# A change to a kernel

A Trainium2 kernel in raw Bass. Each change is traced through the code before it is run; then its result is given, and at the end why.

## The inputs

From the reference program:

~~~python
D_MODEL = 1024
BATCH = 1
SEQ = 256
DEPTH = 2
N_A = DEPTH // 2
N_B = DEPTH - N_A
CONV_W = 3
N_HEADS = 8
HEAD_DIM = D_MODEL // N_HEADS
BLOCK = 256
TOPK = 3
Q_CHUNK = 32
ROT_DIM = HEAD_DIM // 4
ROPE_THETA = 500000.0
MEM_LEN = 256
MEM_HEADS = 4
MEM_HEAD_DIM = D_MODEL // MEM_HEADS
D_FF = ((8 * D_MODEL + 3 * 256 - 1) // (3 * 256)) * 256
EPS = 1e-6
DEPTH_2 = 1
DN_HEADS = 8
DN_HEAD_DIM = 128
DN_WIDTH = DN_HEADS * DN_HEAD_DIM
CONV_K = 5
CHUNK = 64
MLA_HEADS = 8
Q_LORA = 512
KV_LORA = 256
NOPE_DIM = 128
ROPE_DIM = 64
V_DIM = 128
QK_DIM = NOPE_DIM + ROPE_DIM
MLA_WIDTH = MLA_HEADS * V_DIM
ROPE_THETA_2 = 10000.0
Q_BLOCK = 128
N_EXPERTS = 16
CAPACITY_FACTOR = 2
D_EXPERT = 1024
N_BRANCHES = 2
N_MOD = 6
IN_SPLITS = (3 * DN_WIDTH,
             DN_WIDTH,
             2 * DN_HEADS,
             2 * DN_HEADS,
             Q_LORA,
             KV_LORA,
             ROPE_DIM,
             N_BRANCHES * D_MODEL)
N_IN = sum(IN_SPLITS)
def setup_inputs(seed=0):
    out = dict(first_inputs(seed))
    for name, value in second_inputs(seed + 1).items():
        if name != "x":
            out[name + "_2"] = value
    return out
def setup_inputs(seed=0):
    import zlib
    import numpy as np
    out = dict(_drawn_inputs(seed))
    spreads = {}
    factors = {'norm_mem': 8.0,
     'norm_memkv': 8.0,
     'norm_ffn': 3.278,
     'norm_final': 2.714,
     'kv_norm': 8.0,
     'b_mod_2': 4.165,
     'g_mix_2': 5.612,
     'a_log_2': 2.745,
     'dn_o_gain_2': 8.0,
     'q_gain_2': 8.0,
     'w_uq_2': 3.131,
     'kv_gain_2': 8.0,
     'g_ffn_2': 5.005}
    for name, (base, spread) in spreads.items():
        noise = np.random.default_rng([zlib.crc32(name.encode()), seed]).standard_normal(out[name].shape)
        drawn = base * np.exp(spread * noise) if base else spread * noise
        out[name] = __import__('jax').numpy.asarray(drawn.astype(out[name].dtype))
    for name, factor in factors.items():
        out[name] = (out[name] * factor).astype(out[name].dtype)
    return out
~~~

## The kernel

This version passes the check below. Parts that the changes do not touch are left out, as marked.

~~~python
import math
import concourse.bass as bass
import numpy as np
from concourse import mybir
ALU = mybir.AluOpType
ACT = mybir.ActivationFunctionType
F32 = mybir.dt.float32
F32R = mybir.dt.float32r
I32 = mybir.dt.int32
AX_X = mybir.AxisListType.X
P = 128
EPS = 1e-6
RING = 4
# ... lines 14 to 17 left out
SEQ = 256
D = 1024
KT = D // P
TT = SEQ // P
D_FF = 2816
FT = D_FF // P
ROT = 32
# ... lines 25 to 29 left out
ROPE_2 = 64
# ... lines 31 to 42 left out
    def do(self, fn, *after):
        self.n += 1
        def run(e):
            for sem, value in after:
                e.wait_ge(sem, value)
            fn(e).then_inc(self.sem, 1)
        self.ops.append(run)
        return (self.sem, self.n)
# ... lines 51 to 54 left out
        self.e, self.sem, self.base, self.k = e, sem, base, 0
# ... lines 56 to 59 left out
    def link_but_one(self, ins, last=False):
# ... lines 61 to 64 left out
def build(nc, A, out):
    sbuf_at = {}
    top = [0]
    def place(name, shape, dt, offset=None):
        size = 4 * int(np.prod(shape[1:]))
        if offset is None:
            offset = top[0]
            top[0] += (size + 31) // 32 * 32
        sbuf_at[name] = offset
        return nc.alloc_sbuf_tensor_at(name, list(shape), dt, offset=BASE + offset)
    BASE = (nc.sbuf_base + 63) // 64 * 64
    S = {n: nc.alloc_semaphore(n) for n in (
# ... lines 77 to 79 left out
    raw_in = [nc.alloc_semaphore(f"raw_in{s}") for s in range(RING)]
# ... lines 81 to 86 left out
    G = bank[:4]
    X = bank[4:]
    raw = [place(f"w_raw{s}", [P, CHUNK_W], F32) for s in range(RING)]
    whi = [place(f"w_hi{s}", [P, CHUNK_W], F32R) for s in range(RING)]
    wlo = [place(f"w_lo{s}", [P, CHUNK_W], F32R, offset=sbuf_at[f"w_raw{s}"]) for s in range(RING)]
    side = [place(f"w_mod{s}", [P, 2, D], F32) for s in range(RING)]
    ident = place("ident", [P, P], F32)
    ones = place("ones", [P, P], F32)
    vcol = place("vcol", [P, 256], F32)
    small = place("small", [P, 192], F32)
# ... lines 97 to 112 stand in the diff
        evac_a = 4
        evac_v = 4
        tiles = None
        bank = 0
    st = Stream()
    def all_used():
        return (S["chunk_used"], RING + st.n)
    def act_evacs():
        return (S["act_evac"], st.evac_a)
# ... lines 122 to 124 left out
    def finish(rows_done):
        stored = nc.alloc_semaphore("stored")
        waits = [all_used(), dve_evacs(), act_evacs(), (S["pool_done"], pool.n)]
# ... lines 128 to 153 left out
    def halves(parts):
        if len(parts) == 2:
            return parts
# ... lines 157 to 163 stand in the diff
        def run(e):
# ... lines 165 to 172 left out
            if beside:
                for c in range(n):
                    one(c, c % RING)
            else:
                loop(e, n, one)
# ... lines 178 to 183 stand in the diff
    def lo_split(e, m, slot):
        e.wait_ge(S["hi_ready"], m + 1)
        e.wait_ge(S["chunk_used"], m + 1)
        w = width_of(m)
        e.tensor_tensor(wlo[slot][:, 0:w], raw[slot][:, 0:w], whi[slot][:, 0:w].bitcast(F32),
# ... lines 189 to 192 left out
    def gemm(n, source, pe_chunk, act_chunk=None, dve_chunk=None, ready=(), act_ready=(),
             dve_ready=(), follow=AHEAD, act_links=0, dve_links=0, banks_of=None, width=CHUNK_W,
             bank0=None, beside=None):
        base = st.n
# ... lines 197 to 201 left out
        st.bank = (b0 + n) % RING
        by_dve = dve_chunk is not None and banks_of != "act"
        evac, e0 = (S["dve_evac"], ev) if by_dve else (S["act_evac"], ea)
        free = [list(bank_free[(b0 + c) % RING]) for c in range(RING)]
        for c in range(max(0, n - RING), n):
            bank_free[(b0 + c) % RING] = [(evac, e0 + c + 1)]
        def run_pe(e):
            for sem, value in ready:
# ... lines 210 to 232 left out
        def runner(split, chunk, waits, sem, evbase, links, chain):
            def run(e):
                def one(c, u):
                    splits(e, c, u, split)
                    if chunk is not None:
# ... lines 238 to 242 left out
                        chunk(e, c, (u + b0) % RING, ch).then_inc(sem, 1)
# ... lines 244 to 260 left out
    def chunk_in_parts(source, parts, bk=None, act_chunk=None, dve_chunk=None, act_ready=(), dve_ready=(), dve_links=0, by_dve=False, split_at=0):
        base, ea, ev, slot = st.n, st.evac_a, st.evac_v, st.n % RING
# ... lines 263 to 267 left out
        st.bank = (bk + 1) % RING
        free = list(bank_free[bk])
# ... lines 270 to 283 left out
        def run_act(e):
# ... lines 285 to 287 left out
            act_chunk(e, 0, bk, None).then_inc(S["act_evac"], 1)
# ... lines 289 to 312 left out
    def cols(W, width=256, first=0):
        K = W.shape[0]
        v = W.rearrange("(k p) n -> p k n", p=P)
        k = K // P
        def source(c, slot):
            return [(slot[:, 0:k * width].rearrange("p (k n) -> p k n", k=k),
                     v[:, :, bass.ds(c * width + first, width)])]
        return source
    def fm_chunk(bh, bl, width=256, kts=KT):
        def chunk(e, c, u, slot):
            for f in range(width // P):
                dst = G[u][:, f * SEQ:(f + 1) * SEQ]
                for k in range(kts):
                    if f == 0:
                        wait_tile(e, k)
                    lo, hi_ = k * width + f * P, k * width + (f + 1) * P
                    e.matmul(dst, whi[slot][:, lo:hi_], bh[:, k, :], start=(k == 0), stop=False)
                    e.matmul(dst, whi[slot][:, lo:hi_], bl[:, k, :], start=False, stop=False)
                    ins = e.matmul(dst, wlo[slot][:, lo:hi_], bh[:, k, :], start=False,
                                   stop=(k == kts - 1))
            return ins
        return chunk
    def tm_chunk(bh, bl, width=256, kts=KT):
        def chunk(e, c, u, slot):
            for t in range(TT):
                dst = G[u][:, t * width:(t + 1) * width]
                for k in range(kts):
                    if t == 0:
                        wait_tile(e, k)
                    xs = slice(t * P, (t + 1) * P)
                    w0, w1 = whi[slot][:, k * width:(k + 1) * width], wlo[slot][:, k * width:(k + 1) * width]
                    e.matmul(dst, bh[:, k, xs], w0, start=(k == 0), stop=False)
                    e.matmul(dst, bh[:, k, xs], w1, start=False, stop=False)
                    ins = e.matmul(dst, bl[:, k, xs], w0, start=False, stop=(k == kts - 1))
            return ins
# ... lines 348 to 369 left out
    def tm_pairs(bh, bl, pairs, width=256):
# ... lines 371 to 380 left out
    def copy_fm(dst):
        flat = dst.rearrange("p k t -> p (k t)")
        return lambda e, c, u, ch: e.activation(flat[:, bass.ds(c * BANK, BANK)], G[u][:, :], ACT.Copy)
    def copy_tm(dst, width=256, first=0):
# ... lines 385 to 387 left out
    def add_tm(dst, width=256):
        def chunk(e, c, u, ch):
            d = dst[:, :, bass.ds(c * width, width)]
            return e.tensor_tensor(d, d, G[u][:, :].rearrange("p (t n) -> p t n", t=TT), ALU.add)
# ... lines 392 to 396 left out
    for n_, k_ in VROWS:
# ... lines 398 to 404 left out
    misc = nc.alloc_semaphore("vectors_in")
# ... lines 406 to 415 stand in the diff
    act.raw(lambda e: e.dma_start(vrow[0:16, 0, :], A["norm_mix"].rearrange("a (k p) -> (a k) p", p=P)).then_inc(mix_in, 16))
    def load_vectors(e):
        for n_, k_ in VROWS[1:]:
# ... lines 419 to 424 left out
        for j, v_ in enumerate((A["b_mod_2"][:, 3 * D:4 * D], A["b_mod_2"][:, 4 * D:5 * D], A["g_ffn_2"])):
# ... lines 426 to 449 stand in the diff
    act.do(lambda e: e.activation(small[:, 160:161], neg_half[:, 0:1], ACT.Square), t_nh)
    for n_ in range(4):
        dve.raw(lambda e, n_=n_: e.memset(small[:, 179 + n_:180 + n_], 0.0).then_inc(S["act_evac"], 1))
        dve.raw(lambda e, n_=n_: e.memset(small[:, 168 + n_:169 + n_], 0.0).then_inc(S["dve_evac"], 1))
        dve.raw(lambda e, n_=n_: e.memset(small[:, 172 + n_:173 + n_], 0.0).then_inc(S["lo_ready"], 1))
    xfree = {0: None, 1: None, 2: None, 3: None}
# ... lines 456 to 458 left out
    def rstd_rows(src, ready, width, half=None, by_act=False):
# ... lines 460 to 462 left out
        a_ = dve.do(lambda e: e.tensor_tensor_reduce(
            out=xn[:, 0, 0:width], in0=src[:, 0, :], in1=src[:, 0, :], scale=1.0, scalar=0.0,
            op0=ALU.mult, op1=ALU.add, accum_out=ss[:, 0:1]), *ready)
# ... lines 466 to 478 left out
    def norm_rows(src, ready, half=None, by_act=False):
        rs, t = rstd_rows(src, ready, D, half, by_act)
        t0 = dve.do(lambda e: e.tensor_scalar(xn[:, 0, :], src[:, 0, :], rs[:, 0:1], None, ALU.mult), t)
# ... lines 482 to 496 left out
    def split_features(toks, gain, bias, free, also=(), into=None, behind=None, whole=None):
# ... lines 498 to 530 left out
    def norm_to_features(src, ready, gain, bias, free, vector=None, whole=None):
# ... lines 532 to 535 left out
        return split_features(turn_rows(xn, rows), gain, bias, free, whole=whole)
    def attention(heads, kts, scale, score, v, pbuf, ptbuf, ready, causal=None, free=(), vector=None, beside=None):
# ... lines 538 to 607 left out
        tp = softmax(0, ts)
# ... lines 609 to 625 left out
        xfree[0] = xfree[1] = t_soft[heads - 1]
        return tl
    xn_rope = place("xn_rope", [P, KT, SEQ], F32, offset=sbuf_at["xn"])
# ... lines 629 to 632 left out
    pb0 = place("pb0", [P, TT, SEQ], F32, offset=F0 + 32832)
    pb1 = place("pb1", [P, TT, SEQ], F32, offset=F0 + 34880)
    ptb = place("ptb", [P, 2, SEQ], F32, offset=F0 + 38976)
# ... lines 636 to 652 left out
    mod_used = nc.alloc_semaphore("mod_used")
    side_in = [nc.alloc_semaphore(f"mod_in{s}") for s in range(RING)]
# ... lines 655 to 658 left out
        n_ = MOD_ORDER.index(v_)
        def load(e):
            if n_:
                e.wait_ge(mod_used, 4 * (n_ - 1) + j + 1)
            e.dma_start(side[j][:, :, :], A["w_mod_2"][0].rearrange("(k p) n -> p k n", p=P)
                        [:, 2 * j:2 * j + 2, v_ * D:(v_ + 1) * D]).then_inc(side_in[j], 16)
        return load
    def modulate(v_, j):
        n_ = MOD_ORDER.index(v_)
        free = list(bank_free[3]) + [t_cw] if j == 0 else []
# ... lines 669 to 687 left out
    mem_in = nc.alloc_semaphore("mem_in")
# ... lines 689 to 691 left out
    for t_ in range(TT):
# ... lines 693 to 701 left out
    th = split_features(turned, lambda k: col("norm_mix", k), None, [t_gain])
# ... lines 703 to 720 left out
    gemm(4, cols(W), fm_chunk(h_hi, h_lo), act_chunk=copy_bc(0), ready=[th])
# ... lines 722 to 727 left out
    pairs = vpair[:, :].rearrange("r (p h) -> r h p", h=2)
# ... lines 729 to 733 left out
    for j, dst in enumerate((bpair[:, 0:8], bpair[:, 8:16], xgain)):
        dve.do(lambda e, j=j, dst=dst: e.tensor_copy(dst.rearrange("p (c h) -> p c h", h=2), by_pair[:, j, :, :]))
# ... lines 736 to 739 left out
    gemm(4, cols(W, first=D), fm_chunk(h_hi, h_lo), act_chunk=copy_bc(4))
    t_bc = act_evacs()
    def conv_chunk(e, c, u, ch):
        k0 = 2 * c
# ... lines 744 to 764 left out
    gemm(4, cols(W, first=2 * D), fm_chunk(h_hi, h_lo), dve_chunk=conv_chunk, dve_links=9,
         dve_ready=[t_bc, t_z0, t_vcol])
    t_conv_out = dve_evacs()
# ... lines 768 to 774 stand in the diff
    def mem_attention(l, features, into, key, vector):
        W = A["mem_w_kv"][l]
# ... lines 777 to 780 left out
        else:
            gemm(1, cols(W, first=D + 512), tm_chunk(*features), act_chunk=copy_tm(vv, first=512), act_ready=[x_ready],
                 beside={0: mod_load(4, 0)})
# ... lines 784 to 794 left out
        to = attention(4, 2, 256 ** -0.5, score, vv, (pb0, pb1), ptb, [act_evacs(), dve_evacs()], free=[all_used()],
                       vector=vector)
# ... lines 797 to 818 left out
        gemm(FT, source, fm_chunk(h_hi, h_lo), act_chunk=act_silu, dve_chunk=dve_gate, dve_links=2,
             ready=[tx], act_ready=[tx], dve_ready=[tx])
# ... lines 821 to 837 left out
    down_bank = nc.alloc_semaphore("down_bank")
# ... lines 839 to 842 left out
        free = [list(w) for w in bank_free]
        all_gated = dve_evacs()
        def chunk(e, c, u, slot):
            if c == 1:
                e.wait_ge(*all_gated)
            last = c == n - 1
            for kb in ([(kk, b) for b in DOWN_BANKS for kk in range(2)] if last else
                       [(kk, b) for kk in range(2) for b in DOWN_BANKS]):
                kk, b = kb
                if c == 0 and kk == 0:
                    for w in free[b]:
                        e.wait_ge(*w)
                k = 2 * c + kk
                for t_ in (b // 2,):
                    for hf in (b % 2,):
                        dst = G[2 * t_ + hf][:, :]
                        w0 = whi[slot][:, kk * D + hf * BANK:kk * D + (hf + 1) * BANK]
                        w1 = wlo[slot][:, kk * D + hf * BANK:kk * D + (hf + 1) * BANK]
                        xh, xl = a_hi[:, k, t_ * P:(t_ + 1) * P], a_lo[:, k, t_ * P:(t_ + 1) * P]
                        e.matmul(dst, xh, w0, start=(k == 0), stop=False)
                        e.matmul(dst, xh, w1, start=False, stop=False)
                        ins = e.matmul(dst, xl, w0, start=False, stop=(k == 2 * n - 1))
                if last and kk == 1 and b != DOWN_BANKS[-1]:
                    ins.then_inc(down_bank, 1)
            return ins
# ... lines 868 to 871 left out
    def gemm_straight(n, source, chunk, beside, held=0):
        base = st.n
        load_chunks(n, source, base, beside)
        def run_pe(e):
            for c in range(n):
                e.wait_ge(S["hi_ready"], base + c + 1)
                e.wait_ge(S["lo_ready"], RING + base + c + 1)
                chunk(e, c, c % RING, (base + c) % RING).then_inc(S["chunk_used"], 1)
# ... lines 880 to 887 left out
    def rope_fm(buf, tiles, tab, swap, rows, ready, tmp, first=0, between=None):
        n = (tiles + 1) // 2
        f = buf[0:rows, :, :].rearrange("p k t -> p (k t)")
        tf = tmp[0:rows, :, :].rearrange("p k t -> p (k t)")
        for j in range(n):
            kk = min(2, tiles - 2 * j)
            b = (first + j) % 4
            w = list(ready) + ([xfree[b]] if xfree[b] else [])
            cs = slice(j * BANK, j * BANK + kk * SEQ)
            tp = pe.do(lambda e, b=b, cs=cs, kk=kk: e.matmul(X[b][0:rows, 0:kk * SEQ], swap[:, :], f[:, cs],
                                                             start=True, stop=True), *w, t_swap)
            td = dve.do(lambda e, b=b, cs=cs, kk=kk: e.tensor_tensor(
                tf[:, cs].rearrange("p (k t) -> p k t", k=kk),
                X[b][0:rows, 0:kk * SEQ].rearrange("p (k t) -> p k t", k=kk),
                tab[:, 1:2, :].broadcast_to((rows, kk, SEQ)), ALU.mult), tp, t_rope, *ready)
            xfree[b] = td
            if between and j in between:
                between[j]()
        b3 = buf[0:rows, 0:tiles, :]
        t = dve.do(lambda e: e.tensor_tensor(b3, b3, tab[:, 0:1, :].broadcast_to((rows, tiles, SEQ)), ALU.mult), td, tp)
        return dve.do(lambda e: e.tensor_tensor(b3, b3, tmp[0:rows, 0:tiles, :], ALU.add), t)
    mem_attention(0, h2, (h_hi, h_lo), lambda k: kT[:, k, :], 1)
    tx, tx1, _ = ffn(0)
# ... lines 911 to 914 left out
    th = split_features(turned, lambda k: col("kv_norm", k), None, [all_used()])
# ... lines 916 to 923 left out
    for _ in v_first:
# ... lines 925 to 930 left out
    t_q = act_evacs()
# ... lines 932 to 941 left out
    for _ in k_first:
        pass
    for _ in keys2_part(1):
        pass
    def memory_parts():
        yield from keys2_part(2, bk=1)
        yield from keys2_part(3, bk=2)
        yield from values2_part(0, bk=0)
        yield from values2_part(1, bk=1)
# ... lines 951 to 953 left out
    to = attention(8, 1, 128 ** -0.5, score1, vv, (pb0, pb1), ptb, [t_q, t1, t_causal],
                   causal=causal, free=[all_used()], vector=0, beside={h: lambda: next(memory_side) for h in range(8)})
    gemm(4, cols(A["moba_w_o"][0]), tm_chunk(a_hi, a_lo), dve_chunk=add_tm(x), ready=[to])
    mem_attention(1, (h_hi, h_lo), h2, lambda k: keys2[k // 6][:, k % 6, :], 4)
    A0 = sbuf_at["a_hi"]
# ... lines 959 to 964 left out
    dtb = place("dtb", [P, 2, 16], F32, offset=KEEP + 128)
# ... lines 966 to 968 left out
    gt_in, gfin_in = nc.alloc_semaphore("gt_in"), nc.alloc_semaphore("gfin_in")
    def load_late(e):
        for w in mem_done:
            e.wait_ge(*w)
        for j, v_ in enumerate((2, 5)):
            e.dma_start(gtb[:, j, :], A["b_mod_2"][:, v_ * D:(v_ + 1) * D].broadcast_to((P, D))).then_inc(gt_in, 16)
        e.dma_start(gfin[:, :], A["norm_final"].rearrange("(a d) -> a d", a=1).broadcast_to((P, D))).then_inc(gfin_in, 16)
        for j, nm in enumerate(("a_log_2", "dt_bias_2")):
            e.dma_start(dtb[:, j, :], A[nm].rearrange("a b c -> a (b c)").broadcast_to((P, 16))).then_inc(gfin_in, 16)
    act.raw(load_late)
    def modulation_prepare():
        after = [all_used(), dve_evacs()]
        row = t_mod["row"]
        t0 = dve.do(lambda e: e.memset(mexp[:, :], 0.0), *after)
# ... lines 983 to 1010 left out
        xfree[0] = t
# ... lines 1012 to 1038 left out
    C_Z, C_B, C_CQ, C_CKV, C_KR, C_G = 3072, 4096, 4128, 4640, 4896, 4960
# ... lines 1040 to 1043 left out
    t_roots = pool.do(lambda e: e.tensor_tensor(roots[:, 2:4], vq[:, 2:4], neg_half[:, 0:2], ALU.pow), t, t_nh)
    t_root1 = pool.do(lambda e: e.tensor_tensor(roots[:, 0:2], vq[:, 0:2], neg_half[:, 0:2], ALU.pow), t_roots)
    t0 = dve.do(lambda e: e.tensor_scalar(nrow[:, 0, :], xn[:, 0, :], roots[:, 2:3], None, ALU.mult), t_roots)
    t1 = act.do(lambda e: e.activation(nrow[:, 1, :], xn[:, 1, :], ACT.Copy, scale=roots[:, 3:4]), t_roots)
    turned = turn_rows(nrow, [t0, t1])
    th = split_features(turned, lambda k: mcol[:, 1, k:k + 1], lambda k: mcol[:, 0, k:k + 1], [all_used()], also=[tcol])
    dve.raw(lambda e, m=st.n + AHEAD - 1: lo_split(e, m, m % RING))
    for t_ in range(TT):
        t_x0 = dve.do(lambda e, t_=t_: e.tensor_scalar(x[:, t_, :], xn[:, t_, :], roots[:, t_:t_ + 1], None, ALU.mult), t_root1, th)
    Win = A["w_in_2"][0]
    S0 = sbuf_at["w_mod0"]
    qn = place("qn", [P, 8, SEQ], F32, offset=F0 + 8192)
    kn = place("kn", [P, 8, SEQ], F32, offset=F0 + 16384)
# ... lines 1057 to 1064 stand in the diff
    ga = place("ga", [P, TT, D], F32, offset=S0 + 8256)
    zs = place("zs", [P, TT, D], F32, offset=S0 + 20544)
# ... lines 1067 to 1093 left out
    blk = place("blk", [P, P], F32, offset=KEEP + 1056)
# ... lines 1095 to 1102 left out
    conv_silu = nc.alloc_semaphore("conv_silu")
    class Conv:
# ... lines 1105 to 1117 left out
        def chunk(self, c, in_parts=False):
            if c == 0:
                for b in range(2):
                    for o_ in (0, SEQ + 2):
                        self.tz = dve.do(lambda e, b=b, o_=o_: e.memset(pad[:, b, :, o_:o_ + 2], 0.0), *self.free)
            self.padded[c] = (S["act_evac"], st.evac_a + 1)
            self.turned[c] = (S["dve_evac"], st.evac_v + 1)
            if c:
                Conv.silus += 1
                self.silu[c - 1] = (conv_silu, Conv.silus)
            def act_pad(e, c_, u, ch):
                if c:
                    self.silu_of(e, c - 1)
                if c >= 2:
                    e.wait_ge(*self.turned[c - 2])
                return e.activation(pad[:, c % 2, :, 2:2 + SEQ], G[u][:, :].rearrange("p (k t) -> p k t", k=2), ACT.Copy)
            def dve_conv(e, c_, u, ch):
                e.wait_ge(*self.padded[c])
                if c >= 2:
                    e.wait_ge(*self.silu[c - 2])
                for w in range(CONV2):
                    for f in range(2):
                        k = (c // 2) * 8 + self.h0 + (c % 2) * 2 + f
                        y = cy[:, c % 2, f, :]
                        src = pad[:, c % 2, f, w:w + SEQ]
                        ins = (e.tensor_scalar(y, src, w5col(w, k), None, ALU.mult) if w == 0 else
                               e.scalar_tensor_tensor(out=y, in0=src, scalar=w5col(w, k), in1=y, op0=ALU.mult, op1=ALU.add))
                        if (w, f) != (CONV2 - 1, 1):
                            ch.link_but_one(ins, last=(w == CONV2 - 1))
                return ins
            if in_parts:
                return chunk_in_parts(self.source(c), [fm_part(h_hi, h_lo, f) for f in range(2)], act_chunk=act_pad,
                                      dve_chunk=dve_conv, dve_links=9, dve_ready=[self.tz])
            gemm(1, self.source(c), fm_chunk(h_hi, h_lo), act_chunk=act_pad, dve_chunk=dve_conv, dve_links=9, banks_of="act",
                 act_ready=[self.tz, *self.free] if c == 0 else [], dve_ready=[self.tz])
# ... lines 1153 to 1157 left out
    def z_part(c, bk=None, pieces=2):
        return chunk_in_parts(cols(Win, first=C_Z + c * 256), [tm_part(h_hi, h_lo, t_, ks_) for t_ in range(TT) for ks_ in np.array_split(range(KT), pieces // 2)],
                              act_chunk=lambda e, c_, u, ch: e.activation(
# ... lines 1161 to 1198 stand in the diff
        t3 = dve.do(lambda e, j=j: e.reciprocal(rl[:, j, :], rl[:, j, :]), t3)
        for k in range(k0, k1):
            g_ = col("q_gain_2", k) if j == 0 else col("kv_gain_2", k - 4)
            t4 = dve.do(lambda e, j=j, k=k, g_=g_: e.scalar_tensor_tensor(
# ... lines 1203 to 1231 stand in the diff
            dst = G[u][:, hh * SEQ:(hh + 1) * SEQ]
            for k in range(2):
                a_ = k * BANK + hh * 256
                w0, w1 = whi[slot][:, a_:a_ + P], wlo[slot][:, a_:a_ + P]
                e.matmul(dst, w0, a_hi[:, 12 + k, :], start=(k == 0), stop=False)
                e.matmul(dst, w0, a_lo[:, 12 + k, :], start=False, stop=False)
                e.matmul(dst, w1, a_hi[:, 12 + k, :], start=False, stop=(k == 1))
        for t_ in range(TT):
            for hh in range(2):
                dst = X[(c + 2) % 4][:, t_ * 256 + hh * P:t_ * 256 + (hh + 1) * P]
                for k in range(2):
                    a_ = k * BANK + hh * 256 + P
                    w0, w1 = whi[slot][:, a_:a_ + P], wlo[slot][:, a_:a_ + P]
                    xs = slice(t_ * P, (t_ + 1) * P)
# ... lines 1246 to 1249 left out
    def ukv_evac(e, c, u, ch):
        e.activation(kn[:, 2 * c:2 * c + 2, :], G[u][:, :].rearrange("p (h t) -> p h t", h=2), ACT.Copy)
        return e.activation(vm[:, :, c * 256:(c + 1) * 256], X[(c + 2) % 4][:, :].rearrange("p (t n) -> p t n", t=TT), ACT.Copy)
    ea_kv = st.evac_a
    gemm(4, cols(A["w_ukv_2"][0], width=512), ukv_chunk, act_chunk=ukv_evac, width=2 * BANK)
    t_ukv = act_evacs()
    for b in range(4):
# ... lines 1257 to 1263 stand in the diff
    conv[0].chunk(2)
# ... lines 1265 to 1271 stand in the diff
    pool.do(lambda e: e.memset(msk[:, 0:2, :, :], 0.0))
    pool.do(lambda e: e.memset(msk[:, 2, :, :], 1.0))
    t = pool.do(lambda e: e.memset(lev[:, :, :], 1.0))
    for b in range(2):
        cs = slice(64 * b, 64 * b + 64)
        pool.do(lambda e, b=b, cs=cs: e.memset(blk[cs, cs], 1.0), t)
        pool.do(lambda e, b=b, cs=cs: e.memset(hal[cs, b, :], 1.0), t)
        t2 = pool.do(lambda e, b=b, cs=cs: e.memset(tri[cs, :, cs], 1.0), t)
        pool.do(lambda e, cs=cs: e.affine_select(out=id64[cs, :], in_=id64[cs, :], compare_op=ALU.not_equal,
                                                 fill=1.0, base=0, pattern=[[-1, CH]], channel_multiplier=1), t2)
        pool.do(lambda e, cs=cs: e.affine_select(out=tri[cs, 0, cs], in_=tri[cs, 0, cs], compare_op=ALU.is_ge,
                                                 fill=0.0, base=0, pattern=[[1, CH]], channel_multiplier=-1), t2)
        pool.do(lambda e, cs=cs: e.affine_select(out=tri[cs, 1, cs], in_=tri[cs, 1, cs], compare_op=ALU.is_ge,
                                                 fill=0.0, base=0, pattern=[[-1, CH]], channel_multiplier=1), t2)
        for m_, d_, sgn, op in ((0, 0, -1, ALU.is_gt), (0, 1, 1, ALU.is_gt), (1, 0, 1, ALU.is_ge),
                                (1, 1, -1, ALU.is_ge), (2, 0, 1, ALU.is_gt), (2, 1, -1, ALU.is_gt)):
# ... lines 1288 to 1290 left out
        for d_ in range(2):
# ... lines 1292 to 1296 left out
        for l in range(6):
# ... lines 1298 to 1302 left out
            t3 = pool.do(lambda e, v_=v_, sz=sz: e.affine_select(
                out=v_, in_=v_, compare_op=ALU.is_ge, fill=0.0, base=sz - 1,
                pattern=[[sz, CH // sz], [0, sz]], channel_multiplier=-1), t3)
    for l in range(5, -1, -1):
        lower = lev[:, l - 1, :] if l else id64[:, :]
        t3 = pool.do(lambda e, l=l, lower=lower: e.tensor_tensor(lev[:, l, :], lev[:, l, :], lower, ALU.subtract), t3)
    t_masks = t3
    steps = gb[:, 6:8, :, :].rearrange("p a t s -> p (a t s)").rearrange("p (g s h) -> p g s h", g=2, s=4)
    def place_of(d_, step):
        c = step if d_ == 0 else 3 - step
        return c // 2, c % 2, slice(64 * (c % 2), 64 * (c % 2) + 64), slice(c * 64, c * 64 + 64)
# ... lines 1314 to 1321 stand in the diff
        t1 = act.do(lambda e: e.activation(s2, s2, ACT.Exp), t1)
        t2 = act.do(lambda e: e.activation(dtb[:, 0, :], dtb[:, 0, :], ACT.Exp), (gfin_in, 48))
        t0 = dve.do(lambda e: e.tensor_scalar(beta, beta, 1.0, None, ALU.add), t0)
        gate_t["beta"] = dve.do(lambda e: e.reciprocal(beta, beta), t0)
# ... lines 1326 to 1328 left out
        t1 = dve.do(lambda e: e.scalar_tensor_tensor(out=s1, in0=s1, scalar=0.0, in1=s2, op0=ALU.max, op1=ALU.add), t1, t)
        t1 = dve.do(lambda e: e.scalar_tensor_tensor(out=gg, in0=s1, scalar=-1.0, in1=dtb[:, 0:1, :].broadcast_to((P, TT, 16)),
# ... lines 1331 to 1334 left out
        for t_ in range(TT):
# ... lines 1336 to 1368 left out
    class Group:
# ... lines 1370 to 1572 left out
        def recur(self, bk, bfree, *free):
# ... lines 1574 to 1581 left out
            for step in range(4):
# ... lines 1583 to 1649 left out
                else:
                    t3 = dve.do(lambda e, dst=dst: e.tensor_tensor(dst, dst, w3(1), ALU.add), tin, t_o)
# ... lines 1652 to 1658 left out
                yield
            for b in range(3):
# ... lines 1661 to 1670 stand in the diff
        if h < 7:
# ... lines 1672 to 1684 stand in the diff
            dst[:, :, first + c * 256:first + (c + 1) * 256], G[u][:, :].rearrange("p (t n) -> p t n", t=TT), func)
    def gate_chunk(dst, col0, func, c, *free):
        gemm(1, cols(Win, first=col0 + c * 256), tm_chunk(h_hi, h_lo), act_chunk=sig_tm(dst, func, c * 256), act_ready=list(free))
# ... lines 1688 to 1693 left out
    def mla_out(c):
        def chunk(e, c_, u, ch):
            cs = slice(c * 256, (c + 1) * 256)
            return e.tensor_tensor(merged[:, :, cs], G[u][:, :].rearrange("p (t n) -> p t n", t=TT), gat[:, :, cs], ALU.mult)
# ... lines 1698 to 1891 left out
        def chunk(e, c_, u, ch):
            if c:
                e.wait_ge(S["dve_evac"], ev_m + c)
            cs = slice(c * 256, (c + 1) * 256)
            ch.link(e.tensor_tensor(mt[:, c % 2, :, :], G[u][:, :].rearrange("p (t n) -> p t n", t=TT), ga[:, :, cs], ALU.mult))
            return e.tensor_tensor(merged[:, :, cs], merged[:, :, cs], mt[:, c % 2, :, :], ALU.add)
# ... lines 1898 to 1984 left out
        def chunk(e, c_, u, ch):
            if c:
                e.wait_ge(S["dve_evac"], ev_r + c)
            cs = slice(c * 256, (c + 1) * 256)
            ch.link(e.tensor_tensor(mt[:, c % 2, :, :], G[u][:, :].rearrange("p (t n) -> p t n", t=TT),
                                    gt[:, 0:1, cs].broadcast_to((P, TT, 256)), ALU.mult))
            return e.tensor_tensor(x[:, :, cs], x[:, :, cs], mt[:, c % 2, :, :], ALU.add)
# ... lines 1992 to 2146 left out
    def sp_experts(e):
        for n_ in range(7, NCH):
            if n_ == 7:
                e.wait_ge(*t_merged)
            elif 9 <= n_ < 17:
                e.wait_ge(S["chunk_used"], RING + first - 4 + (n_ - 9) // 2 + 1)
# ... lines 2153 to 2228 left out
    g2_in = nc.alloc_semaphore("g_final_in")
    def load_g2(e):
        for w in done_before:
            e.wait_ge(*w)
        e.dma_start(gf2[:, :], A["g_final_2"].rearrange("(a d) -> a d", a=1).broadcast_to((P, D))).then_inc(g2_in, 16)
    act.raw(load_g2)
    def act_experts(e):
# ... lines 2236 to 2242 left out
        def hidden_T(x_):
# ... lines 2244 to 2246 left out
            e.activation(hT[x_ % 2][:, :, :], XT[:, 0:W4].rearrange("p (c q) -> p c q", c=2), ACT.Copy).then_inc(e_hT, 1)
# ... lines 2248 to 2295 left out
    rows_done = [[act.do(lambda e, t_=t_: e.activation(x[:, t_, 0:BANK], x[:, t_, 0:BANK], ACT.Copy, scale=rstd[:, t_:t_ + 1]),
                         inv_rms[t_], gained_rows[t_, 0])] for t_ in range(TT)]
    rows_done[0].append(dve.do(lambda e: e.tensor_scalar(x[:, 0, c1], x[:, 0, c1], rstd[:, 0:1], None, ALU.mult), inv_rms[0], gained_rows[0, 1]))
    rows_done[1].append(dve.do(lambda e: e.scalar_tensor_tensor(out=x[:, 1, c1], in0=G[3][:, :], scalar=rstd[:, 1:2], in1=gf2[:, c1],
# ... lines 2300 to 2310 stand in the diff
    from concourse.bass_utils import run_bass_kernel_spmd
    nc = bacc.Bacc("TRN2", target_bir_lowering=False, num_devices=1, dynamic_dma_scratch_size=1024)
    arrays, A = {}, {}
    for name, value in list(inputs.items()) + list(constants().items()):
        a = np.ascontiguousarray(value)
        arrays[f"in_{name}_dram"] = a
        A[name] = nc.dram_tensor(f"in_{name}_dram", a.shape, mybir.dt.from_np(a.dtype), kind="ExternalInput").ap()
# ... lines 2318 to 2321 left out
~~~

## The check

Each version is built for the chip and then run in the instruction-level simulator with its race detector on. The run must end, and the outputs must be finite and agree with the reference within bounds. A version can fail by a data race, a semaphore race, a deadlock, NaN or inf, wrong values, a read of memory that it has not written, or a refusal by the build. The simulator fills memory that was never written with NaN and refuses most reads of bytes that still belong to an earlier tile. The race detector takes semaphore waits and drains, with what follows from them, as order. Queue order serves between TensorE's matmuls and transposes, except in the row-tile case below; on another engine it does not order a compute instruction's write after an earlier compute instruction's read, whatever the distance. It also counts as data races, when nothing orders them, two engines on one PSUM bank and 32-partition quadrant, reads included; two matmuls from different row tiles of one tiling mode into one bank and quadrant; and two Pool instructions in which different Q7 cores both read or both write the same 16 partitions, the cores being counted from each operand's start partition. A wait on an engine's compute instruction covers its earlier compute instructions. Most reads of SBUF or PSUM bytes last written under another tensor's name are refused, padding included.

## Change 1, to the kernel above

~~~diff
--- before.py
+++ after.py
@@ -97,16 +97,15 @@
     neg_half = place("neg_half", [P, 4], F32)
     eps = place("eps", [P, 4], F32)
     swap1 = place("swap1", [ROT, ROT], F32)
-    swap2 = place("swap2", [ROPE_2, ROPE_2], F32)
     rope1 = place("rope1", [ROT, 2, SEQ], F32)
-    rope2 = place("rope2", [ROPE_2, 2, SEQ], F32)
+    rope2 = place("rope2", [P, 2, SEQ], F32)
     x = place("x", [P, TT, D], F32)
     h_hi = place("h_hi", [P, KT, SEQ], F32R)
     h_lo = place("h_lo", [P, KT, SEQ], F32R)
     xn = place("xn", [P, TT, D], F32)
     a_hi = place("a_hi", [P, FT, SEQ], F32R)
     a_lo = place("a_lo", [P, FT, SEQ], F32R)
-    invf = place("invf", [ROPE_2, 2], F32)
+    invf = place("invf", [P, 2], F32)
     F0 = top[0]
     class Stream:
         n = 0
@@ -157,7 +156,7 @@
         (dst, src), = parts
         h = dst.shape[1] // 2
         return [(dst[:, 0:h, :], src[:, 0:h, :]), (dst[:, h:2 * h, :], src[:, h:2 * h, :])]
-    narrow = {}
+    narrow, also_in = {}, {}
     def width_of(m):
         return narrow.get(m, CHUNK_W) if isinstance(m, int) else CHUNK_W
     def load_chunks(n, source, base, beside=None):
@@ -178,6 +177,8 @@
         sp.raw(run)
     def hi_split(e, m, slot):
         e.wait_ge(raw_in[slot], (m - slot) * (LANDED // RING) + LANDED)
+        if isinstance(m, int) and m in also_in:
+            e.wait_ge(*also_in[m])
         e.wait_ge(S["chunk_used"], m + 1)
         w = width_of(m)
         e.activation(whi[slot][:, 0:w], raw[slot][:, 0:w], ACT.Copy).then_inc(S["hi_ready"], 1)
@@ -406,10 +407,10 @@
     mix_in = nc.alloc_semaphore("first_gain_in")
     x_in = nc.alloc_semaphore("x_in")
     pos_in = nc.alloc_semaphore("positions_in")
-    ang = place("ang", [ROPE_2, 4, SEQ], F32, offset=sbuf_at["a_hi"] + 16384)
-    pos_f = place("pos_f", [ROPE_2, 2, SEQ], F32, offset=sbuf_at["a_hi"] + 20480)
-    angles = place("angles", [ROPE_2, 4, SEQ], F32, offset=sbuf_at["a_lo"] + 16384)
-    pos_i = place("pos_i", [ROPE_2, 2, SEQ], I32, offset=sbuf_at["a_lo"] + 20480)
+    ang = place("ang", [P, 4, SEQ], F32, offset=sbuf_at["a_hi"] + 16384)
+    pos_f = place("pos_f", [P, 2, SEQ], F32, offset=sbuf_at["a_hi"] + 20480)
+    angles = place("angles", [P, 4, SEQ], F32, offset=sbuf_at["a_lo"] + 16384)
+    pos_i = place("pos_i", [P, 2, SEQ], I32, offset=sbuf_at["a_lo"] + 20480)
     def load_x(e):
         e.dma_start(x[:, :, :], A["x"][0].rearrange("(t p) d -> p t d", p=P)).then_inc(x_in, 16)
     act.raw(load_x)
@@ -426,24 +427,23 @@
             e.dma_start(vpair[4 * j:4 * j + 4, :], v_.rearrange("a (c n) -> (a c) n", c=4)).then_inc(misc, 16)
         e.dma_start(invf[:, :], A["inv_freq"]).then_inc(pos_in, 16)
         for j, nm in enumerate(("positions", "positions_2")):
-            e.dma_start(pos_i[:, j, :], A[nm].broadcast_to((ROPE_2, SEQ))).then_inc(pos_in, 16)
+            e.dma_start(pos_i[:, j, :], A[nm].broadcast_to((P, SEQ))).then_inc(pos_in, 16)
     MISC = (misc, 16 * (len(VROWS) + 4))
     t_ones = pool.do(lambda e: e.memset(ones[:, :], 1.0))
     t_nh = pool.do(lambda e: e.memset(neg_half[:, :], -0.5))
     t = pool.do(lambda e: e.memset(eps[:, :], EPS))
     t_eps = pool.do(lambda e: e.memset(eps[:, 0:1], 128 * EPS), t)
     pool.do(lambda e: e.memset(ident[:, :], 0.0))
-    pool.do(lambda e: e.memset(swap1[:, :], 0.0))
-    t = pool.do(lambda e: e.memset(swap2[:, :], 0.0))
+    t = pool.do(lambda e: e.memset(swap1[:, :], 0.0))
     t_id = pool.do(lambda e: e.affine_select(out=ident[:, :], in_=ident[:, :], compare_op=ALU.not_equal,
                                              fill=1.0, base=0, pattern=[[-1, P]], channel_multiplier=1), t)
-    for sw, n_ in ((swap1, ROT), (swap2, ROPE_2)):
-        t = pool.do(lambda e, sw=sw, n_=n_: e.affine_select(
-            out=sw[:, :], in_=sw[:, :], compare_op=ALU.not_equal, fill=-1.0, base=-(n_ // 2),
-            pattern=[[-1, n_]], channel_multiplier=1), t)
-        t = pool.do(lambda e, sw=sw, n_=n_: e.affine_select(
-            out=sw[:, :], in_=sw[:, :], compare_op=ALU.not_equal, fill=1.0, base=n_ // 2,
-            pattern=[[-1, n_]], channel_multiplier=1), t)
+    def half_swap(sw, n_, t):
+        for fill, base in ((-1.0, -(n_ // 2)), (1.0, n_ // 2)):
+            t = pool.do(lambda e, fill=fill, base=base: e.affine_select(
+                out=sw, in_=sw, compare_op=ALU.not_equal, fill=fill, base=base,
+                pattern=[[-1, n_]], channel_multiplier=1), t)
+        return t
+    t = half_swap(swap1[:, :], ROT, t_id)
     t_swap = t
     for n_ in range(4):
         dve.raw(lambda e, n_=n_: e.memset(small[:, 164 + n_:165 + n_], 0.0).then_inc(S["chunk_used"], 1))
@@ -768,7 +768,7 @@
     tiles_of[t_conv_out] = [(S["dve_evac"], ev0 + k // 2 + 1) for k in range(KT)]
     gemm(4, cols(A["mem_w_kv"][0]), fm_chunk(*h2), act_chunk=copy_fm(kT), ready=[t_memkv], act_ready=[t_conv_out],
          beside={j: mod_load(1, j) for j in range(4)})
-    for j, (tab, n_) in enumerate(((rope1, ROT), (rope2, ROPE_2))):
+    for j, (tab, n_) in enumerate(((rope1, ROT), (rope2, P))):
         for q in range(2):
             t_rope = act.do(lambda e, j=j, q=q, tab=tab, n_=n_: e.activation(tab[:, q, :], angles[0:n_, 2 * j + q, :], ACT.Sin), t_ang)
     gemm(4, cols(A["conv_w_out"][0]), tm_chunk(a_hi, a_lo), dve_chunk=add_tm(x), ready=[t_conv_out])
@@ -1057,8 +1057,14 @@
     vm = place("vm", [P, TT, D], F32, offset=F0 + 24576)
     AU = 14 * SEQ * 4
     lat = place("lat", [P, 6, SEQ], F32, offset=A0 + AU)
-    krr = place("krr", [ROPE_2, 1, SEQ], F32, offset=A0 + AU + 6144)
-    qr = place("qr", [ROPE_2, 8, SEQ], F32, offset=sbuf_at["a_lo"] + AU)
+    B0 = sbuf_at["a_lo"] + AU
+    krr = place("krr", [P, SEQ], F32, offset=A0 + AU + 6144)
+    krt = place("krt", [P, SEQ], F32, offset=A0 + AU + 7168)
+    krz = [place(f"krz{b}", [P, SEQ], F32, offset=A0 + AU + 1024 * b) for b in range(2)]
+    qr = place("qr", [P, 4, SEQ], F32, offset=B0)
+    krab = place("krab", [96, SEQ], F32, offset=B0 + 4096)
+    krT = place("krT", [P, TT, 2, ROPE_2], F32, offset=B0 + 5120)
+    swap2 = place("swap2", [P, P], F32, offset=B0 + 6144)
     ab = place("ab", [P, TT, 32], F32, offset=KEEP + 288)
     merged = place("merged", [P, TT, D], F32, offset=F0 + 8192)
     gat = place("gat", [P, TT, D], F32, offset=F0 + 16384)
@@ -1161,38 +1167,46 @@
                                   zs[:, :, c * 256:(c + 1) * 256], G[u][:, :].rearrange("p (t n) -> p t n", t=TT),
                                   ACT.Copy if c < 2 else ACT.Silu),
                               act_ready=[mod_done], bk=bk)
-    gemm(3, cols(Win, first=C_CQ), fm_chunk(h_hi, h_lo), act_chunk=copy_fm(lat[:, :, :]), ready=[th], act_ready=[th])
     sq = place("sq", [P, 6, SEQ], F32, offset=XN)
     rl = place("rl", [P, 2, SEQ], F32, offset=XN + 6144)
-    t = act.do(lambda e: e.activation(sq[:, :, :], lat[:, :, :], ACT.Square), act_evacs(), th, t_x0)
+    def lat_evac(e, c, u, ch):
+        x3 = G[u][:, :].rearrange("p (k t) -> p k t", k=2)
+        e.activation(lat[:, 2 * c:2 * c + 2, :], x3, ACT.Copy)
+        return e.activation(sq[:, 2 * c:2 * c + 2, :], x3, ACT.Square)
+    t = pool.do(lambda e: e.memset(swap2[:, :], 0.0), th)
+    for b in range(2):
+        cs = slice(64 * b, 64 * b + 64)
+        t_swap2 = half_swap(swap2[cs, cs], ROPE_2, t)
+    gemm(3, cols(Win, first=C_CQ), fm_chunk(h_hi, h_lo), act_chunk=lat_evac, ready=[th], act_ready=[th, t_x0])
+    t = act_evacs()
     def kr_source(c, slot):
         v = Win.rearrange("(k p) n -> p k n", p=P)
         dst = slot[:, 0:KT * 96].rearrange("p (k n) -> p k n", k=KT)
         return [(dst[:, :, 0:64], v[:, :, C_KR:C_KR + 64]), (dst[:, :, 64:96], v[:, :, C_B:C_B + 32])]
     def kr_chunk(e, c, u, slot):
         for k in range(KT):
-            w0, w1 = whi[slot][:, k * 96:k * 96 + 64], wlo[slot][:, k * 96:k * 96 + 64]
-            e.matmul(G[u][0:64, 0:SEQ], w0, h_hi[:, k, :], start=(k == 0), stop=False)
-            e.matmul(G[u][0:64, 0:SEQ], w0, h_lo[:, k, :], start=False, stop=False)
-            e.matmul(G[u][0:64, 0:SEQ], w1, h_hi[:, k, :], start=False, stop=(k == KT - 1))
-        for t_ in range(TT):
-            for k in range(KT):
-                w0, w1 = whi[slot][:, k * 96 + 64:k * 96 + 96], wlo[slot][:, k * 96 + 64:k * 96 + 96]
-                xs = slice(t_ * P, (t_ + 1) * P)
-                d_ = G[u][:, SEQ + t_ * 32:SEQ + t_ * 32 + 32]
-                e.matmul(d_, h_hi[:, k, xs], w0, start=(k == 0), stop=False)
-                e.matmul(d_, h_hi[:, k, xs], w1, start=False, stop=False)
-                ins = e.matmul(d_, h_lo[:, k, xs], w0, start=False, stop=(k == KT - 1))
+            w0, w1 = whi[slot][:, k * 96:k * 96 + 96], wlo[slot][:, k * 96:k * 96 + 96]
+            e.matmul(G[u][0:96, 0:SEQ], w0, h_hi[:, k, :], start=(k == 0), stop=False)
+            e.matmul(G[u][0:96, 0:SEQ], w0, h_lo[:, k, :], start=False, stop=False)
+            ins = e.matmul(G[u][0:96, 0:SEQ], w1, h_hi[:, k, :], start=False, stop=(k == KT - 1))
         return ins
     def kr_evac(e, c, u, ch):
-        e.activation(krr[:, 0, :], G[u][0:64, 0:SEQ], ACT.Copy)
-        return e.activation(ab[:, :, :], G[u][:, SEQ:SEQ + 64].rearrange("p (t n) -> p t n", t=TT), ACT.Copy)
+        return e.activation(krab[:, :], G[u][0:96, 0:SEQ], ACT.Copy)
     gemm(1, kr_source, kr_chunk, act_chunk=kr_evac, width=KT * 96)
-    t_lat = act_evacs()
+    t_krab = act_evacs()
+    sums_done = {}
     for j, (k0, k1) in enumerate(((0, 4), (4, 6))):
         for k in range(k0, k1):
-            tp = pe.do(lambda e, j=j, k=k, k0=k0, k1=k1: e.matmul(X[j][:, 0:SEQ], ones[:, :], sq[:, k, :],
-                                                                  start=(k == k0), stop=(k == k1 - 1)), t, xfree[j])
+            sums_done[j] = pe.do(lambda e, j=j, k=k, k0=k0, k1=k1: e.matmul(X[j][:, 0:SEQ], ones[:, :], sq[:, k, :],
+                                                                            start=(k == k0), stop=(k == k1 - 1)), t, xfree[j])
+    for t_ in range(TT):
+        tp = pe.do(lambda e, t_=t_: e.transpose(X[2][:, t_ * 96:t_ * 96 + 96], krab[:, t_ * P:(t_ + 1) * P], ident[0:96, 0:96]),
+                   t_krab, xfree[2])
+    x3 = X[2][:, 0:TT * 96].rearrange("p (t n) -> p t n", t=TT)
+    t_krT = act.do(lambda e: e.activation(krT[:, :, :, :], x3[:, :, 0:64].rearrange("p t (a n) -> p t a n", a=1).broadcast_to((P, TT, 2, ROPE_2)), ACT.Copy), tp)
+    t_ab = xfree[2] = act.do(lambda e: e.activation(ab[:, :, :], x3[:, :, 64:96], ACT.Copy), tp)
+    for j, (k0, k1) in enumerate(((0, 4), (4, 6))):
+        tp = sums_done[j]
         t2 = dve.do(lambda e, j=j, n_=(k1 - k0) * P: e.tensor_scalar(rl[:, j, :], X[j][:, 0:SEQ], 1.0 / n_, EPS, ALU.mult, ALU.add), tp, th)
         xfree[j] = t2
         t3 = act.do(lambda e, j=j: e.activation(rl[:, j, :], rl[:, j, :], ACT.Sqrt), t2)
@@ -1203,29 +1217,45 @@
                 out=lat[:, k, :], in0=lat[:, k, :], scalar=g_, in1=rl[:, j, :], op0=ALU.mult, op1=ALU.mult), t3)
     t5 = act.do(lambda e: e.activation(a_hi[:, 8:14, :], lat[:, :, :], ACT.Copy), t4)
     t_l = dve.do(lambda e: e.tensor_tensor(a_lo[:, 8:14, :], lat[:, :, :], a_hi[:, 8:14, :].bitcast(F32), ALU.subtract), t5)
-    krt = place("krt", [ROPE_2, 1, SEQ], F32, offset=A0 + AU + 7168)
-    rope_fm(krr, 1, rope2, swap2, ROPE_2, [t_lat], krt, first=2)
     conv = [Conv(0, mod_done), None]
-    for c in range(2):
-        conv[0].chunk(c)
+    conv[0].chunk(0)
+    for t_ in range(TT):
+        tp = pe.do(lambda e, t_=t_: e.transpose(X[3][:, t_ * P:(t_ + 1) * P], krT[:, t_, :, :].rearrange("p a n -> p (a n)"), ident[:, :]),
+                   t_krT, xfree[3])
+    t_krr = xfree[3] = act.do(lambda e: e.activation(krr[:, :], X[3][:, 0:SEQ], ACT.Copy), tp)
+    conv[0].chunk(1)
     def uq_chunk(e, c, u, slot):
         e.wait_ge(*(xfree_at[c] if c < 2 else (S["act_evac"], ea_uq + c - 1)))
-        for hh in range(2):
-            for (m, o, dst) in ((P, 0, G[u][:, hh * SEQ:(hh + 1) * SEQ]),
-                                (64, P, X[c % 2][0:64, hh * SEQ:(hh + 1) * SEQ])):
-                for k in range(4):
-                    a_ = k * 384 + hh * 192 + o
-                    w0, w1 = whi[slot][:, a_:a_ + m], wlo[slot][:, a_:a_ + m]
-                    e.matmul(dst, w0, a_hi[:, 8 + k, :], start=(k == 0), stop=False)
-                    e.matmul(dst, w0, a_lo[:, 8 + k, :], start=False, stop=False)
-                    ins = e.matmul(dst, w1, a_hi[:, 8 + k, :], start=False, stop=(k == 3))
+        w_hi, w_lo = (w[slot][:, 0:4 * 384].rearrange("p (k n) -> p k n", k=4) for w in (whi, wlo))
+        pairs = [(G[u][:, hh * SEQ:(hh + 1) * SEQ], lambda w, k, hh=hh: w[:, k, 2 * P * hh:2 * P * hh + P]) for hh in range(2)]
+        pairs.append((X[c % 2][:, 0:SEQ], lambda w, k: w[:, k, P:2 * P]))
+        for dst, of in pairs:
+            for k in range(4):
+                e.matmul(dst, of(w_hi, k), a_hi[:, 8 + k, :], start=(k == 0), stop=False)
+                e.matmul(dst, of(w_hi, k), a_lo[:, 8 + k, :], start=False, stop=False)
+                ins = e.matmul(dst, of(w_lo, k), a_hi[:, 8 + k, :], start=False, stop=(k == 3))
         return ins
     def uq_evac(e, c, u, ch):
         e.activation(qn[:, 2 * c:2 * c + 2, :], G[u][:, :].rearrange("p (h t) -> p h t", h=2), ACT.Copy)
-        return e.activation(qr[:, 2 * c:2 * c + 2, :], X[c % 2][0:64, :].rearrange("p (h t) -> p h t", h=2), ACT.Copy)
+        return e.activation(qr[:, c, :], X[c % 2][:, 0:SEQ], ACT.Copy)
     xfree_at = dict(xfree)
     ea_uq = st.evac_a
-    gemm(4, cols(A["w_uq_2"][0], width=384), uq_chunk, act_chunk=uq_evac, ready=[t_l], act_ready=[t_l], width=4 * 384)
+    rotated_in = [nc.alloc_semaphore(f"rotated_in{c}") for c in range(4)]
+    def uq_views(c, slot):
+        v = A["w_uq_2"][0].rearrange("(k p) n -> p k n", p=P)[:, :, c * 384:(c + 1) * 384]
+        return slot[:, 0:4 * 384].rearrange("p (k n) -> p k n", k=4), v
+    def uq_source(c, slot):
+        dst, v = uq_views(c, slot)
+        return [(dst[:, :, 0:192], v[:, :, 0:192]), (dst[:, :, 256:384], v[:, :, 192:320])]
+    def uq_rotated(c):
+        def load(e):
+            dst, v = uq_views(c, raw[(uq0 + c) % RING])
+            e.dma_start(dst[:, :, 192:256], v[:, :, 320:384]).then_inc(rotated_in[c], 16)
+        return load
+    uq0 = st.n
+    also_in.update({uq0 + c: (rotated_in[c], 16) for c in range(4)})
+    gemm(4, uq_source, uq_chunk, act_chunk=uq_evac, ready=[t_l], act_ready=[t_l], width=4 * 384,
+         beside={c: uq_rotated(c) for c in range(4)})
     def ukv_chunk(e, c, u, slot):
         e.wait_ge(*(xfree_at[2 + c] if c < 2 else (S["act_evac"], ea_kv)))
         for hh in range(2):
@@ -1257,7 +1287,15 @@
         xfree[b] = t_ukv
     z_side = z_part(0)
     next(z_side)
-    t_q = rope_fm(qr, 8, rope2, swap2, ROPE_2, [t_ukv], xn_rope, between={1: lambda: next(z_side)})
+    t_kz = pool.do(lambda e: e.memset(krz[0][64:128, :], 0.0), t_l)
+    t_kz = pool.do(lambda e: e.memset(krz[1][0:64, :], 0.0), t_kz)
+    tp = pe.do(lambda e: e.matmul(X[2][:, 0:SEQ], swap2[:, :], krr[:, :], start=True, stop=True), t_krr, t_swap2, xfree[2])
+    td = xfree[2] = dve.do(lambda e: e.tensor_tensor(krt[:, :], X[2][:, 0:SEQ], rope2[:, 1, :], ALU.mult), tp, t_rope)
+    t = dve.do(lambda e: e.tensor_tensor(krr[:, :], krr[:, :], rope2[:, 0, :], ALU.mult), td)
+    for b in range(2):
+        cs = slice(64 * b, 64 * b + 64)
+        dve.do(lambda e, b=b, cs=cs: e.tensor_tensor(krz[b][cs, :], krr[cs, :], krt[cs, :], ALU.add), t, t_l)
+    t_q = rope_fm(qr, 4, rope2, swap2, P, [t_ukv, t_swap2], xn_rope)
     t_rope2 = t_q
     for _ in z_side:
         pass
@@ -1265,7 +1303,7 @@
     def pool_last():
         return (S["pool_done"], pool.n)
     OUT = 30000.0
-    t = pool.do(lambda e: e.memset(blk[:, :], 0.0), t_rope2)
+    t = pool.do(lambda e: e.memset(blk[:, :], 0.0), t_rope2, t_kz)
     pool.do(lambda e: e.memset(tri[:, :, :], 0.0))
     pool.do(lambda e: e.memset(hal[:, :, :], 0.0))
     pool.do(lambda e: e.memset(id64[:, :], 0.0))
@@ -1314,8 +1352,8 @@
     beta, gg, gc, eg, be, ek, s1, s2 = (gb[:, j, :, :] for j in range(8))
     gate_t = {}
     def gates():
-        t0 = act.do(lambda e: e.activation(beta, ab[:, :, 0:16], ACT.Exp, scale=-1.0), t_lat, t_rope2)
-        t = dve.do(lambda e: e.tensor_tensor(s1, ab[:, :, 16:32], dtb[:, 1:2, :].broadcast_to((P, TT, 16)), ALU.add), t_lat, t_rope2, (gfin_in, 48))
+        t0 = act.do(lambda e: e.activation(beta, ab[:, :, 0:16], ACT.Exp, scale=-1.0), t_ab, t_rope2)
+        t = dve.do(lambda e: e.tensor_tensor(s1, ab[:, :, 16:32], dtb[:, 1:2, :].broadcast_to((P, TT, 16)), ALU.add), t_ab, t_rope2, (gfin_in, 48))
         t1 = dve.do(lambda e: e.tensor_scalar(s2, s1, -1.0, None, ALU.mult), t)
         t1 = dve.do(lambda e: e.tensor_tensor(s2, s2, s1, ALU.min), t1)
         yield
@@ -1661,10 +1699,13 @@
                 bfree[b] = [t3]
             self.done = [*o_done, t3, (S["pe_done"], pe.n)]
     def beside_heads():
+        yield from conv[0].chunk(3, in_parts=True)
         yield from conv[0].chunk(4, in_parts=True)
         yield from conv[0].chunk(5, in_parts=True)
-        yield from z_part(1)
     heads_side = beside_heads()
+    def z_second():
+        for _ in z_part(1):
+            pass
     group = [Group(0), Group(1)]
     gates_side, unit_side = gates(), group[0].unit(lambda: [(st.bank + j) % RING for j in range(4)], t_rope2)
     def beside_head(h):
@@ -1672,13 +1713,13 @@
             next(heads_side)
         if h in (1, 2, 4, 5, 6, 7):
             next(gates_side)
-        if h in (3, 4, 5, 6):
+        for _ in range({4: 1, 6: 1, 7: 2}.get(h, 0)):
             next(unit_side)
     def score2(e, h, t_, dst):
         e.matmul(dst, qn[:, h, t_ * P:(t_ + 1) * P], kn[:, h, :], start=True, stop=False)
-        return e.matmul(dst, qr[:, h, t_ * P:(t_ + 1) * P], krr[:, 0, :], start=False, stop=True)
-    to = attention(8, 1, 192 ** -0.5, score2, vm, (pb0, pb1), ptb, [t_ukv, t_rope2], free=[all_used()],
-                   beside={"first": lambda: conv[0].chunk(3), **{h: lambda h=h: beside_head(h) for h in range(1, 8)}})
+        return e.matmul(dst, qr[:, h // 2, t_ * P:(t_ + 1) * P], krz[h % 2][:, :], start=False, stop=True)
+    to = attention(8, 1, 192 ** -0.5, score2, vm, (pb0, pb1), ptb, [t_ukv, t_rope2, t_kz], free=[all_used()],
+                   beside={"first": z_second, **{h: lambda h=h: beside_head(h) for h in range(1, 8)}})
     conv[0].last_silu()
     def sig_tm(dst, func, first=0):
         return lambda e, c, u, ch: e.activation(
@@ -2300,11 +2341,11 @@
                                                                 op0=ALU.mult, op1=ALU.mult), inv_rms[1], (g2_in, 16)))
     return finish(rows_done)
 def constants():
-    inv = np.zeros((ROPE_2, 2), np.float32)
+    inv = np.zeros((P, 2), np.float32)
     f1 = np.float32(THETA_1) ** (-np.arange(0, ROT, 2, dtype=np.float32) / np.float32(ROT))
     f2 = np.float32(THETA_2) ** (-np.arange(ROPE_2 // 2, dtype=np.float32) / np.float32(ROPE_2 // 2))
-    inv[:, 0] = np.tile(f1, 4)
-    inv[:, 1] = np.tile(f2, 2)
+    inv[:, 0] = np.tile(f1, 8)
+    inv[:, 1] = np.tile(f2, 4)
     return {"inv_freq": inv}
 def kernel(**inputs):
     import concourse.bacc as bacc
~~~

### Trace

1. Hunks in order.
- Constants area: `swap2` leaves the static area, `rope2` and `invf` grow from 64 to 128 partitions.
- `also_in` is added, with a wait in `hi_split`.
- `ang`, `pos_f`, `angles`, `pos_i` become 128 partitions, and the positions DMA broadcasts to P.
- Pool setup: `half_swap` builds `swap1` only. The Sin loop takes `(rope2, P)`.
- New places: `krr`, `krt`, `krz0/1`, `qr`, `krab`, `krT`, `swap2`.
- `lat_evac` writes `lat` and `sq`; `kr_chunk` makes one 96-row product; transposes go through X[2] and X[3].
- `uq` takes three DMAs per chunk, with `rotated_in` semaphores and a new column order.
- `krz` construction; `rope_fm` on 4 tiles.
- Pool masks wait on `t_kz`; gates wait on `t_ab`.
- The work beside attention is reordered; `score2` uses `qr[h//2]` and `krz[h%2]`; `inv` becomes 128 rows.

2. Space and tables. Bytes per partition depend on the free size: `rope2` stays 2048 B, `invf` 8 B, and `swap2` frees 256 B. `inv[:, 0] = np.tile(f1, 8)` is 16*8 = 128 rows, `np.tile(f2, 4)` is 32*4 = 128. `rope1` still reads `angles[0:32]`. The angle arithmetic itself is left out. Rows 64 to 127 of `rope2` repeat rows 0 to 63, as the stacked heads need. Closed for the printed lines.

3. Placement. `a_lo` has 22*1024 = 22528 B; `B0` is at +14336. `qr` takes 14336..18432, `krab` ..19456, `krT` ..20480 (2*2*64*4 = 1024), `swap2` 20480..20992. All fit in the old `qr` extent, 14336..22528, and do not meet `a_lo[:, 8:14]`, which ends at 14336. In `a_hi`, `lat` takes 14336..20480, `krr` ..21504, `krt` ..22528, and `krz` lies on `lat[:, 0:2]`.

4. Early writers. `krab` and `swap2` are written before the old first write of `qr`. Could older `a_lo` readers still run? `memset(swap2[:, :], 0.0), th` waits on `th`, whose `split_features` was given `[all_used()]`, so PE reads are past. ACT's `krab` write follows `act_ready=[th, t_x0]`. Closed.

5. Pool. Is the full `swap2` memset ordered with `affine_select` on `swap2[64:128]`, whose cores count from 64? Both `half_swap` chains start with a wait on `t`, the memset, and each select waits on the one before. The two blocks are disjoint partitions. Inside a block, -1 goes where p - i = 32 and +1 where i - p = 32, as before. The off-diagonal blocks stay 0. `krz[0][64:128]` and `krz[1][0:64]` share neither bytes nor partitions. Closed.

6. `lat_evac`. Two activations read G; only the second increments, and a wait on it covers the first. `sq` lies on `xn`, read by DVE (`t_x0`) and by ACT in `t1`. Is ACT's own earlier read ordered? `th` follows `turn_rows(nrow, [t0, t1])`, so the `th` wait carries `t1`. `t = act_evacs()` is taken after the three chunks, so the sums wait for all six tiles.

7. `kr_chunk`. Weights `k*96 : k*96+96` give `G[u][0:96, 0:256]`, one group, start at k=0, stop at k=7. `kr_evac` copies it to `krab` (96 partitions). The transposes take `krab[:, t_*128:...]` with `ident[0:96, 0:96]`, giving 128x96 at columns 0 and 96 of X[2], 192 columns in one bank. `krT` takes columns 0:64 twice through a zero step, `ab` takes 64:96. `xfree[2] = t_ab` is the later ACT read, so it covers both. Is `xfree[2]` a real wait rather than None? Its earlier settings are left out; the passing `uq`/`ukv` code waits on the saved entries unconditionally, but that proves X[3] only. `rope_fm` would set all four banks on an eight-tile call; those calls are not printed.

8. X[3]. `krT[:, t_]` as 128x128 transposes to rows n and 64+n, so `krr` holds the rotary key twice. PE meets the transposes after chunk 0's matmuls; they wait on `t_krT`, issued on ACT before that chunk's evacuation. `t_krr` follows on ACT. No instruction before `t_krr` on ACT needs it, so no cycle appears.

9. `uq` columns. A chunk is nope0 0:128, rope0 128:192, nope1 192:320, rope1 320:384. The DMAs put v[0:192] at 0:192, v[192:320] at 256:384, v[320:384] at 192:256; the 384 columns are covered exactly. `uq_chunk` reads 0:128, 256:384 and 128:256. Correct, and X[c%2] carries head 2c below and head 2c+1 above partition 64.

10. Third DMA. `halves` returns the two parts, so `raw_in` still rises by its usual amount. Does the split wait for the third? `also_in` holds (`rotated_in[c]`, 16) for m = uq0+c, and the lookup is at emission, after the dictionary is filled, so splits issued ahead by the conv chunks see it. If the ACT loop had a register c, `isinstance(m, int)` would be false. `uq_evac` indexes `2 * c:2 * c + 2` and `uq_chunk` tests `c < 2`, which points to Python integers at n = 4. `lo_split` waits on `hi_ready`, so it follows too. Slot `(uq0 + c) % RING` agrees with `(base + c) % RING`. Whether `beside` is called after the slot wait in `load_chunks` is left out.

11. PSUM reuse. uq chunks 0 and 1 wait on X[0], X[1] via `xfree_at`; chunk 2 waits `ea_uq + 1`, chunk 0's evacuation. ukv chunks 0 and 1 use X[2], X[3] with `t_ab` and `t_krr`; chunks 2 and 3 wait `ea_kv`. Closed.

12. `krz`. Pool and DVE writes wait on `t_l`, which follows `t5`, so all `lat` reads are past. `td` waits for PE; the in-place `krr` product waits `td`, so PE's read is done. Inputs and output of each add share `cs`, hence a quadrant. Attention waits `t_kz` and `t_rope2`; the latter is later on DVE and covers both adds. `score2` multiplies zeros against the other head's rows, which are finite.

13. Could a mask written after `t_rope2` lie on `krz`? Most mask offsets are left out; only `blk` at KEEP+1056 is visible. This stays open, with no printed line against it.

14. `rope_fm(qr, 4, ...)`: n = 2, X[0] and X[1] after `t_ukv`; `tmp` covers 4096 B of `sq`, whose PE reads precede `tp`. `z_side` is drained afterwards.

15. Beside attention. `if h < 7` gives six steps at h = 1..6. Before: chunks 4, 5 and z(1); now chunks 3, 4, 5, each of two parts, so the sum stays six. Unit steps: h=4 one, h=6 one, h=7 two, total four as before. At h=4 chunk 4 has had both parts, and `act_pad` for 4 runs `silu_of(3)`, so q and k are complete. At 4, 6 and 7 no chunk is half done. `padded` and `silu` indices run 2, 3, 4, 5 in order. Closed.

16. Weighing. No printed line fails. The riskiest new access is the split of a `uq` slot with its third DMA, closed by `e.wait_ge(*also_in[m])`. Residual risk is in the unseen mask offsets and the place of the `beside` call. The forecast is a pass.

Verdict before the run: it passes the check (chance of passing: 77 in 100).

### Result

The version passed the check.

## Why change 1 passed

A near version failed with a semaphore race:

~~~text
SemaphoreRace: Activation (I-13668) waits for semaphore $132 rotated_in >= 16, which can be met by SP (I-18793) (incremented it to 16) and also by SP (I-18801) (incremented it to 48): on hardware the wait may pass after either.
~~~

From that version to this one:

~~~diff
--- before.py
+++ after.py
@@ -1241,5 +1241,5 @@
     xfree_at = dict(xfree)
     ea_uq = st.evac_a
-    rotated_in = nc.alloc_semaphore("rotated_in")
+    rotated_in = [nc.alloc_semaphore(f"rotated_in{c}") for c in range(4)]
     def uq_views(c, slot):
         v = A["w_uq_2"][0].rearrange("(k p) n -> p k n", p=P)[:, :, c * 384:(c + 1) * 384]
@@ -1251,8 +1251,8 @@
         def load(e):
             dst, v = uq_views(c, raw[(uq0 + c) % RING])
-            e.dma_start(dst[:, :, 192:256], v[:, :, 320:384]).then_inc(rotated_in, 16)
+            e.dma_start(dst[:, :, 192:256], v[:, :, 320:384]).then_inc(rotated_in[c], 16)
         return load
     uq0 = st.n
-    also_in.update({uq0 + c: (rotated_in, 16 * (c + 1)) for c in range(4)})
+    also_in.update({uq0 + c: (rotated_in[c], 16) for c in range(4)})
     gemm(4, uq_source, uq_chunk, act_chunk=uq_evac, ready=[t_l], act_ready=[t_l], width=4 * 384,
          beside={c: uq_rotated(c) for c in range(4)})
@@ -1289,5 +1289,5 @@
     next(z_side)
     t_kz = pool.do(lambda e: e.memset(krz[0][64:128, :], 0.0), t_l)
-    t_kz = pool.do(lambda e: e.memset(krz[1][0:64, :], 0.0), t_l)
+    t_kz = pool.do(lambda e: e.memset(krz[1][0:64, :], 0.0), t_kz)
     tp = pe.do(lambda e: e.matmul(X[2][:, 0:SEQ], swap2[:, :], krr[:, :], start=True, stop=True), t_krr, t_swap2, xfree[2])
     td = xfree[2] = dve.do(lambda e: e.tensor_tensor(krt[:, :], X[2][:, 0:SEQ], rope2[:, 1, :], ALU.mult), tp, t_rope)
@@ -1304,5 +1304,5 @@
         return (S["pool_done"], pool.n)
     OUT = 30000.0
-    t = pool.do(lambda e: e.memset(blk[:, :], 0.0), t_rope2)
+    t = pool.do(lambda e: e.memset(blk[:, :], 0.0), t_rope2, t_kz)
     pool.do(lambda e: e.memset(tri[:, :, :], 0.0))
     pool.do(lambda e: e.memset(hal[:, :, :], 0.0))
@@ -1714,5 +1714,5 @@
         if h in (1, 2, 4, 5, 6, 7):
             next(gates_side)
-        if h in (4, 5, 6, 7):
+        for _ in range({4: 1, 6: 1, 7: 2}.get(h, 0)):
             next(unit_side)
     def score2(e, h, t_, dst):
~~~

The place most easily broken is the third DMA of each `uq` chunk, which writes `dst[:, :, 192:256]` outside the `raw_in` count. Here each chunk has its own semaphore: `.then_inc(rotated_in[c], 16)`, and `hi_split` waits through `e.wait_ge(*also_in[m])` on `(rotated_in[c], 16)`. Only one DMA can meet each wait.

The near version used one `rotated_in` for all four, with waits of `16 * (c + 1)`. Its message says the wait for 16 could be met by one SP DMA or by another that brought the count to 48. The message states the rule. The Trainium skill's DMA page gives the reason: a DMA's 16 increments come from engines that finish independently, so with two DMAs in flight on one semaphore, early increments of a later one can fill an earlier one's count. The columns read could then be stale.

The same step also chains the second `krz` memset on `t_kz`, adds `t_kz` to the `blk` memset, and moves `unit_side` steps. The near run's message does not speak of these, so what they prevented is not run separately.

On a chip. No chip run of this version is shown, and a pass in the simulator leaves that open.

The trace in hindsight. The forecast was right. Step 10 decided it: it named the wait on (`rotated_in[c]`, 16), but asked only whether the split waits at all, and did not say why one semaphore per chunk is needed. Steps 7, 10 and 13 leaned on left-out lines: earlier `xfree` entries, the `beside` call's place and the mask offsets. The run showed no race at any of them.

Step 15 holds in "At 4, 6 and 7 no chunk is half done": six `next(heads_side)` calls at h = 1 to 6 leave chunk 4 half done after h = 3 and complete after h = 4, and chunk 5 half done after h = 5; so no chunk is half done after the call at h = 4 or 6, or at h = 7, and `beside_head` makes that call before the unit steps.

To carry over. When a change adds DMAs that can be in flight together, check that each increment that a wait does not count is ordered after that wait or after the increments that it counts, or give each buffer slot in flight its own semaphore.
